# A change to a kernel

A Trainium2 kernel in Tile for eight cores. Each change is traced through the code before it is run; then its result is given, and at the end why.

## The inputs

From the reference program:

~~~python
D_MODEL = 2048
BATCH = 1
SEQ = 256
DEPTH = 1
PLE_DIM = 256
CONV_WIDTH = D_MODEL // 2
CONV_K = 3
HG_DK = 128
HG_DV = 128
HG_HEADS = (D_MODEL // 2) // HG_DV
CHUNK = 32
D_FF = ((8 * D_MODEL // 3 + 127) // 128) * 128
LN_EPS = 1e-5
RMS_EPS = 1e-6
ALPHA = (2.0 * DEPTH) ** 0.25
BETA = (8.0 * DEPTH) ** -0.25
MIX_SIZES = (CONV_WIDTH,) * 3 + (HG_HEADS * HG_DK,) * 2 + (HG_HEADS * HG_DV,) * 2 + (D_MODEL,) * 2
MIX_COLS = sum(MIX_SIZES)
kernel_name = "hybrid_conv_hgrn2_macaron_deepnorm"
_drawn_inputs = setup_float32
def setup_float32(seed: int = 0) -> dict:
    key = jax.random.key(0)
    ks = jax.random.split(key, 18)
    nrm = lambda k, shape, scale: jax.random.normal(k, shape, jnp.float32) * scale
    L = DEPTH
    return {
        "x": nrm(ks[0], (BATCH, SEQ, D_MODEL), 1.0),
        "p": nrm(ks[1], (L, BATCH, SEQ, PLE_DIM), 1.0),
        "ln_g": 1.0 + nrm(ks[2], (L, 4, D_MODEL), 0.02),
        "ln_b": nrm(ks[3], (L, 4, D_MODEL), 0.02),
        "ffn1_w_in": nrm(ks[4], (L, D_MODEL, 2 * D_FF), D_MODEL ** -0.5),
        "ffn1_w_out": nrm(ks[5], (L, D_FF, D_MODEL), BETA * D_FF ** -0.5),
        "mix_w_in": nrm(ks[6], (L, D_MODEL, MIX_COLS), D_MODEL ** -0.5),
        "conv_w": nrm(ks[7], (L, CONV_K, CONV_WIDTH), CONV_K ** -0.5),
        "hg_lower_bound": nrm(ks[8], (L + 1, HG_HEADS * HG_DK), 0.1),
        "hg_norm_w": 1.0 + nrm(ks[9], (L, HG_DV), 0.02),
        "branch_w_conv": nrm(ks[10], (L, CONV_WIDTH, D_MODEL), BETA * CONV_WIDTH ** -0.5),
        "branch_w_hgrn": nrm(ks[11], (L, HG_HEADS * HG_DV, D_MODEL), BETA * (HG_HEADS * HG_DV) ** -0.5),
        "mix_w_out": nrm(ks[12], (L, D_MODEL, D_MODEL), BETA * D_MODEL ** -0.5),
        "ffn2_w_in": nrm(ks[13], (L, D_MODEL, 2 * D_FF), D_MODEL ** -0.5),
        "ffn2_w_out": nrm(ks[14], (L, D_FF, D_MODEL), BETA * D_FF ** -0.5),
        "ple_w_gate": nrm(ks[15], (L, D_MODEL, D_MODEL), D_MODEL ** -0.5),
        "ple_w_proj": nrm(ks[16], (L, PLE_DIM, D_MODEL), BETA * PLE_DIM ** -0.5),
    }
def setup_float32(seed=0):
    import zlib
    import numpy as np
    out = dict(_drawn_inputs(seed))
    spreads = {}
    factors = {'hg_lower_bound': 8.0, 'hg_norm_w': 8.0}
    for name, (base, spread) in spreads.items():
        noise = np.random.default_rng([zlib.crc32(name.encode()), seed]).standard_normal(out[name].shape)
        drawn = base * np.exp(spread * noise) if base else spread * noise
        out[name] = __import__('jax').numpy.asarray(drawn.astype(out[name].dtype))
    for name, factor in factors.items():
        out[name] = (out[name] * factor).astype(out[name].dtype)
    return out
def setup_inputs():
    return {k: jnp.asarray(v).astype(jnp.bfloat16) for k, v in setup_float32(0).items()}
~~~

## The kernel

This version passes the check below.

~~~python
import numpy as np
import ml_dtypes
from concourse import mybir
import concourse.bass as bass
from concourse.kernels.custom_comms import mesh
S8 = ("core_a", "core_b", "hbm")
RG = [list(range(8))]
BF = mybir.dt.bfloat16
I32 = mybir.dt.int32
F32 = mybir.dt.float32
ACT = mybir.ActivationFunctionType
ALU = mybir.AluOpType
ALPHA = 2.0 ** 0.25
LN_EPS = 1e-5
RMS_EPS = 1e-6
FF = 688
KT = [128, 128, 128, 128, 128, 48]
def input_shard_spec():
    return {
        "ffn1_w_out": (None, S8, None),
        "ffn2_w_out": (None, S8, None),
        "conv_w": (None, None, S8),
        "hg_lower_bound": (None, S8),
        "branch_w_conv": (None, None, S8),
        "branch_w_hgrn": (None, None, S8),
        "mix_w_out": (None, S8, None),
        "ple_w_gate": (None, None, S8),
        "ple_w_proj": (None, None, S8),
    }
def _masks():
    s = np.arange(128)[:, None]
    t = np.arange(128)[None, :]
    out = np.zeros((128, 8, 128), np.float32)
    for l in range(7):
        m = 64 >> l
        out[:, l] = (s // (2 * m) == t // (2 * m)) & ((s // m) % 2 == 0) & ((t // m) % 2 == 1)
    out[:, 7] = s == t
    return out
def kernel(tc, ins, outs):
    nc = tc.nc
    PE, V, A, G, SP = nc.tensor, nc.vector, nc.scalar, nc.gpsimd, nc.sync
    pid = nc.sync.partition_id()
    sync_dep = mybir.DependencyInfo(mybir.DependencyClass.Sync, mybir.DependencyReason.DATA)
    order_dep = mybir.DependencyInfo(mybir.DependencyClass.NoSync, mybir.DependencyReason.DATA)
    masks_np = _masks().reshape(128, 1024).astype(ml_dtypes.bfloat16)
    ident_np = np.eye(128, dtype=np.float32).astype(ml_dtypes.bfloat16)
    masks_d = nc.inline_tensor(masks_np, name="gla_masks")
    ident_d = nc.inline_tensor(ident_np, name="ident_tbl")
    with tc.sbuf_pool(name="wts", bufs=1) as wp, tc.sbuf_pool(name="acts", bufs=1) as ap, \
            tc.sbuf_pool(name="work", bufs=2) as wk, tc.psum_pool(name="ps", bufs=8) as pp:
        def bank(dt=F32):
            return pp.tile([128, 512 if dt == F32 else 1024], dt, name="bank", tag="bank")
        chain = {}
        def mm_(bk, dst, lhsT, rhs, start, stop):
            i = PE.matmul(dst, lhsT, rhs, start=start, stop=stop)
            prev = chain.get(id(bk))
            if prev is not None:
                tc.add_manual_dep(i.ins, prev[1].ins.name, order_dep, reason="bank order")
            chain[id(bk)] = (bk, i)
        x_d = ins["x"][0]
        xraw, xload = [], []
        for h in range(2):
            xr = ap.tile([128, 2048], BF, name=f"xraw{h}", tag=f"xraw{h}")
            xload.append(SP.dma_start(out=xr[:], in_=x_d[h * 128:(h + 1) * 128, :]))
            xraw.append(xr)
        ident = ap.tile([128, 128], BF, name="ident")
        A.dma_start(out=ident[:], in_=ident_d[:, :])
        warm = bank()
        for _ in range(40):
            PE.matmul(warm[:, 0:128], ident[:], ident[:], start=True, stop=True)
        xor_ = wk.tile([32, 2048], BF, name="xor", tag="send")
        SP.dma_start(out=xor_[:], in_=x_d.rearrange("(h n) d -> h n d", h=2)[:, bass.ds(pid * 16, 16), :])
        masks = ap.tile([128, 8, 128], BF, name="masks")
        A.dma_start(out=masks[:].rearrange("p a b -> p (a b)"), in_=masks_d[:, :])
        issued = []
        def wload(out, in_):
            i = SP.dma_start(out=out, in_=in_)
            if len(issued) >= 4:
                tc.add_manual_dep(i.ins, issued[-4].ins.name, sync_dep, reason="load window")
            issued.append(i)
        def load_ffn(n, otags):
            w_in = ins[f"ffn{n}_w_in"][0]
            w_out = ins[f"ffn{n}_w_out"][0]
            win, wout = [], []
            for k in range(16):
                t = wp.tile([128, 1408], BF, name=f"win{n}_{k}", tag=f"win{k}")
                G.memset(t[:, 1392:1408], 0.0)
                wload(t[:, 0:704], w_in[k * 128:(k + 1) * 128, bass.ds(pid * FF, 704)])
                wload(t[:, 704:1392], w_in[k * 128:(k + 1) * 128, 5504:11008][:, bass.ds(pid * FF, FF)])
                win.append(t)
            for k in range(6):
                t = wp.tile([128, 2048], BF, name=f"wout{n}_{k}", tag=otags[k])
                if k == 5:
                    G.memset(t[:, :], 0.0)
                wload(t[:KT[k]], w_out[k * 128:k * 128 + KT[k], :])
                wout.append(t)
            return win, wout
        def load_mix():
            w = ins["mix_w_in"][0]
            res = {}
            secs = w[:, 0:7168].rearrange("p (s n) -> p s n", s=7)
            gat = w[:, 7168:11264].rearrange("p (s n) -> p s n", s=2)
            for nm, lo, hi in (("hg", 3, 7), ("cv", 0, 3), ("gt", 0, 2)):
                ts = []
                for k in range(16):
                    if k % 4 == 0:
                        c = 128 * (hi - lo) if nm != "gt" else 512
                        t = wp.tile([128, 4, c], BF, name=f"mix_{nm}{k // 4}", tag=f"mix_{nm}{k // 4}")
                    if nm == "gt":
                        src, d = gat[k * 128:(k + 1) * 128, :, bass.ds(pid * 256, 256)], 2
                    else:
                        src, d = secs[k * 128:(k + 1) * 128, lo:hi, bass.ds(pid * 128, 128)], hi - lo
                    wload(t[:, k % 4, :].rearrange("p (a b) -> p a b", a=d), src)
                    ts.append(t[:, k % 4, :])
                res[nm] = ts
            return res
        def load_rows(key, nk, cols, tag):
            per = 2048 // cols
            ts = []
            for i in range((nk + per - 1) // per):
                n = min(per, nk)
                t = wp.tile([128, n, cols], BF, name=f"w_{key}{i}", tag=tag[i])
                wload(t[:], ins[key][0, i * per * 128:(i * per + n) * 128, :].rearrange("(k p) n -> p k n", p=128))
                ts += [t[:, k, :] for k in range(n)]
            return ts
        ffn1 = load_ffn(1, [f"wout{k}" for k in range(6)])
        lng = ap.tile([128, 4, 16], F32, name="lng")
        lnb = ap.tile([128, 4, 16], F32, name="lnb")
        for key, dst in (("ln_g", lng), ("ln_b", lnb)):
            raw = ap.tile([64, 128], BF, name=f"raw_{key}")
            A.dma_start(out=raw[:], in_=ins[key][0].rearrange("l (j p) -> (l j) p", p=128))
            b = bank(BF)
            PE.transpose(b[:, 0:64], raw[:], ident[:64, :64])
            V.tensor_copy(dst[:].rearrange("p a b -> p (a b)"), b[:, 0:64])
        craw = ap.tile([6, 128], BF, name="craw")
        A.dma_start(out=craw[0:3, :], in_=ins["conv_w"][0])
        A.dma_start(out=craw[3:5, :], in_=ins["hg_lower_bound"][:, :])
        A.dma_start(out=craw[5:6, :], in_=ins["hg_norm_w"][:, :])
        cst = ap.tile([128, 8], F32, name="cst")
        b = bank(BF)
        PE.transpose(b[:, 0:6], craw[:], ident[:6, :6])
        V.tensor_copy(cst[:, 0:6], b[:, 0:6])
        normw = cst[:, 5:6]
        lbt = ap.tile([128, 4], F32, name="lbt")
        V.tensor_sub(lbt[:, 0:1], cst[:, 3:4], cst[:, 4:5])
        A.activation(lbt[:, 1:2], lbt[:, 0:1], ACT.Tanh, scale=0.5)
        V.tensor_scalar(lbt[:, 2:3], lbt[:, 1:2], 0.25, 0.75, op0=ALU.mult, op1=ALU.add)
        V.tensor_scalar(lbt[:, 3:4], lbt[:, 1:2], -0.25, 0.25, op0=ALU.mult, op1=ALU.add)
        fA, fB = lbt[:, 2:3], lbt[:, 3:4]
        epsr = ap.tile([128, 1], F32, name="epsr")
        V.memset(epsr[:], RMS_EPS)
        onesd = ap.tile([128, 128], F32, name="onesd")
        V.memset(onesd[:], 1.0 / 2048.0)
        onesr = ap.tile([128, 128], BF, name="onesr")
        V.memset(onesr[:], 1.0 / 128.0)
        xT = []
        for h in range(2):
            t = ap.tile([128, 16, 128], BF, name=f"xT{h}", tag=f"yall{h}")
            for q in range(2):
                b = bank(BF)
                for j in range(8):
                    PE.transpose(b[:, j * 128:(j + 1) * 128], xraw[h][:, (q * 8 + j) * 128:(q * 8 + j + 1) * 128], ident[:])
                dst = t[:, q * 8:(q + 1) * 8, :].rearrange("p a b -> p (a b)")
                (V.tensor_copy if q == 0 else A.copy)(dst, b[:])
            xT.append(t)
        ax = []
        b = bank(BF)
        for j in range(16):
            PE.transpose(b[:, j * 32:(j + 1) * 32], xor_[:, j * 128:(j + 1) * 128], ident[:32, :32])
        for h in range(2):
            t = ap.tile([128, 16, 16], F32, name=f"ax0_{h}")
            V.tensor_scalar(t[:], b[:, 0:512].rearrange("p (j h t) -> p j h t", j=16, h=2)[:, :, h, :], ALPHA, None, op0=ALU.mult)
            ax.append(t)
        mixw = load_mix()
        bwc = load_rows("branch_w_conv", 8, 256, ["wout0"])
        bwh = load_rows("branch_w_hgrn", 8, 256, ["wout1"])
        wmo = load_rows("mix_w_out", 2, 2048, ["wout2", "wout3"])
        ffn2 = load_ffn(2, ["mix_hg0", "mix_hg1", "mix_hg2", "mix_hg3", "mix_gt0", "mix_gt1"])
        wg = load_rows("ple_w_gate", 16, 256, ["mix_gt2", "mix_gt3"])
        wpj = load_rows("ple_w_proj", 2, 256, ["mix_cv0"])
        def evac(i, dst, src, scale=None):
            if i % 2 == 0:
                if scale is None:
                    V.tensor_copy(dst, src)
                else:
                    V.tensor_scalar(dst, src, scale, None, op0=ALU.mult)
            else:
                if scale is None:
                    A.copy(dst, src)
                else:
                    A.mul(dst, src, scale)
        def ffn_in(h, rhs, w):
            win, _ = w
            banks = [bank() for _ in range(3)]
            for k in range(16):
                for m in range(11):
                    g = m // 4
                    mm_(banks[g], banks[g][:, (m % 4) * 128:(m % 4 + 1) * 128], win[k][:, m * 128:(m + 1) * 128], rhs(k),
                        k == 0 and m % 4 == 0, k == 15 and m in (3, 7, 10))
            hT = ap.tile([128, 6, 128], BF, name="hT", tag=f"hT{h}")
            sa = wk.tile([128, 6, 128], F32, name="sa", tag="D")
            G.memset(hT[64:128, 5, :], 0.0)
            v3 = lambda t: t.rearrange("p (a b) -> p a b", b=128)
            A.activation(sa[:, 0:4, :].rearrange("p a b -> p (a b)"), banks[0][:], ACT.Silu)
            A.activation(sa[:, 4, :], banks[1][:, 0:128], ACT.Silu)
            A.activation(sa[0:64, 5, :], banks[1][0:64, 128:256], ACT.Silu)
            V.tensor_mul(hT[0:64, 0:3, :], sa[0:64, 0:3, :], v3(banks[1][64:128, 128:512]))
            V.tensor_mul(hT[64:128, 0:2, :], sa[64:128, 0:2, :], v3(banks[1][0:64, 256:512]))
            V.tensor_mul(hT[0:64, 3:6, :], sa[0:64, 3:6, :], v3(banks[2][64:128, 0:384]))
            V.tensor_mul(hT[64:128, 2:5, :], sa[64:128, 2:5, :], v3(banks[2][0:64, 0:384]))
            return hT
        def down(h, lhs, rhs, nk, scale=None):
            send = wk.tile([128, 8, 16, 16], BF, name="send", tag="send")
            for q in range(4):
                b = bank()
                for j in range(4):
                    for k in range(nk):
                        mm_(b, b[:, j * 128:(j + 1) * 128], lhs(k, q * 4 + j), rhs(k), k == 0, k == nk - 1)
                evac(q, send[:, :, q * 4:(q + 1) * 4, :].rearrange("p s j t -> p j s t"),
                     b[:].rearrange("p (j s t) -> p j s t", j=4, s=8), scale)
            return send
        def a2a(h, send, f):
            recv = wk.tile([128, 8, f], BF, name="recv", tag="D" if f == 256 else "recv32")
            mesh.tile_mesh_alltoall_device(tc, recv[:], send, replica_groups=RG, stream=f"s{h}")
            return recv
        def allgather(h, mine, f, tag):
            t = ap.tile([128, 8, f], BF, name="xall", tag=f"{tag}{h}")
            mesh.tile_mesh_allgather_device(tc, t[:], mine, "R p f -> S p R f", replica_groups=RG, stream=f"s{h}")
            return t
        def layernorm(h, y, li, last=False):
            A.activation(y[:, 1, :], y[:, 0, :], ACT.Square)
            st = wk.tile([128, 2, 16], F32, name="st")
            V.tensor_reduce(st[:], y[:].rearrange("p a (j t) -> p a t j", j=16), op=ALU.add, axis=mybir.AxisListType.X)
            b = bank()
            PE.matmul(b[:, 0:32], onesd[:], st[:].rearrange("p a t -> p (a t)"), start=True, stop=True)
            s2 = wk.tile([128, 4, 16], F32, name="s2")
            V.tensor_copy(s2[:, 0:2, :].rearrange("p a t -> p (a t)"), b[:, 0:32])
            V.tensor_mul(s2[:, 2, :], s2[:, 0, :], s2[:, 0, :])
            V.tensor_sub(s2[:, 3, :], s2[:, 1, :], s2[:, 2, :])
            V.tensor_scalar(s2[:, 1, :], s2[:, 3, :], LN_EPS, None, op0=ALU.add)
            v_, r_, t_ = s2[:, 1, :], s2[:, 3, :], s2[:, 2, :]
            V.tensor_scalar(t_.bitcast(I32), v_.bitcast(I32), 1, None, op0=ALU.logical_shift_right)
            V.tensor_scalar(r_.bitcast(I32), t_.bitcast(I32), -1.0, float(0x5F3759DF), op0=ALU.mult, op1=ALU.add)
            for _ in range(3):
                V.scalar_tensor_tensor(t_, r_, -0.5, r_, op0=ALU.mult, op1=ALU.mult)
                V.tensor_mul(t_, t_, v_)
                V.scalar_tensor_tensor(r_, t_, 1.5, r_, op0=ALU.add, op1=ALU.mult)
            y3 = y[:, 0, :].rearrange("p (j t) -> p j t", j=16)
            bc = lambda v: v.unsqueeze(1).to_broadcast([128, 16, 16])
            bj = lambda v: v.unsqueeze(2).to_broadcast([128, 16, 16])
            yn = wk.tile([128, 16, 16], F32, name="yn")
            V.tensor_sub(yn[:], y3, bc(s2[:, 0, :]))
            V.tensor_mul(yn[:], yn[:], bc(s2[:, 3, :]))
            V.tensor_mul(yn[:], yn[:], bj(lng[:, li, :]))
            yb = wk.tile([128, 16, 16], BF, name="yb")
            V.tensor_tensor(yb[:], yn[:], bj(lnb[:, li, :]), op=ALU.add)
            if last:
                return yb, None
            a = ap.tile([128, 16, 16], F32, name=f"ax{li}_{h}", tag=f"axn{h}{li % 2}")
            G.tensor_add(a[:], yn[:], bj(lnb[:, li, :]))
            G.tensor_scalar(a[:], a[:], ALPHA, None, op0=ALU.mult)
            return yb, a
        def reduce_ln(h, recv, scale, axh, li):
            r2 = wk.tile([128, 1024], BF, name="r2", tag="E")
            rv = recv[:].rearrange("p r f -> p (r f)")
            V.tensor_add(r2[:], rv[:, 0:1024], rv[:, 1024:2048])
            r1 = wk.tile([128, 512], F32, name="r1", tag="Kd")
            V.tensor_add(r1[:], r2[:, 0:512], r2[:, 512:1024])
            r0 = wk.tile([128, 256], F32, name="r0")
            V.tensor_add(r0[:], r1[:, 0:256], r1[:, 256:512])
            y = wk.tile([128, 2, 256], F32, name="y", tag="Qd")
            V.scalar_tensor_tensor(y[:, 0, :], r0[:], scale, axh[:].rearrange("p j t -> p (j t)"), op0=ALU.mult, op1=ALU.add)
            return layernorm(h, y, li)
        def xrhs(t):
            return lambda j: t[:, :, j * 16:(j + 1) * 16]
        def ffn(li, w, xs, axs):
            hs, sends = [], []
            for h in range(2):
                hT = ffn_in(h, xs[h], w)
                sends.append(down(h, lambda k, j: w[1][k][:, j * 128:(j + 1) * 128],
                                  lambda k, hT=hT: hT[:, k, :], 6))
            return finish(sends, 0.5, axs, li)
        def finish(sends, scale, axs, li):
            xs, axn = [], []
            for h in range(2):
                recv = a2a(h, sends[h][:].rearrange("p s j t -> p s (j t)"), 256)
                yb, a = reduce_ln(h, recv, scale, axs[h], li)
                xs.append(xrhs(allgather(h, yb[:].rearrange("p j t -> p (j t)"), 256, "xall")))
                axn.append(a)
            return xs, axn
        xs, axs = ffn(0, ffn1, [lambda j: xT[0][:, j, :], lambda j: xT[1][:, j, :]], ax)
        praw = ap.tile([128, 2, 256], BF, name="praw")
        A.dma_start(out=praw[:], in_=ins["p"][0, 0].rearrange("(h t) c -> t h c", h=2))
        pT = ap.tile([128, 2, 2, 128], BF, name="pT")
        b = bank(BF)
        for h in range(2):
            for c in range(2):
                PE.transpose(b[:, (h * 2 + c) * 128:(h * 2 + c + 1) * 128], praw[:, h, c * 128:(c + 1) * 128], ident[:])
        V.tensor_copy(pT[:].rearrange("p a b c -> p (a b c)"), b[:, 0:512])
        state = {}
        def mix(h, x):
            b0, b1, b2 = bank(), bank(), bank()
            for nm, bk, n in (("hg", b0, 4), ("cv", b1, 3), ("gt", b2, 4)):
                for k in range(16):
                    wt = mixw[nm][k]
                    for m in range(n):
                        mm_(bk, bk[:, m * 128:(m + 1) * 128], wt[:, m * 128:(m + 1) * 128], x(k), k == 0 and m == 0, k == 15 and m == n - 1)
            ysend = wk.tile([128, 2, 128], BF, name="ysend")
            vT = wk.tile([128, 128], BF, name="vT")
            A.copy(vT[:], b0[:, 256:384])
            th = wk.tile([128, 128], F32, name="th")
            A.activation(th[:], b0[:, 128:256], ACT.Tanh, scale=0.5)
            q = wk.tile([128, 128], BF, name="q")
            A.activation(q[:], b0[:, 0:128], ACT.Silu)
            sg = wk.tile([128, 128], F32, name="sg")
            A.activation(sg[:], b0[:, 384:512], ACT.Silu)
            lf = wk.tile([128, 128], F32, name="lf")
            A.activation(lf[:], th[:], ACT.Ln, scale=fB, bias=fA)
            k_ = wk.tile([128, 128], BF, name="k_")
            fBn = lbn
            V.tensor_scalar(k_[:], th[:], fBn, fB, op0=ALU.mult, op1=ALU.add)
            cum = wk.tile([128, 128], F32, name="cum")
            V.tensor_tensor_scan(cum[:], lf[:], lf[:], 0.0, op0=ALU.add, op1=ALU.bypass)
            D = wk.tile([128, 8, 128], F32, name="D")
            for l in range(7):
                m = 64 >> l
                cv = cum[:].rearrange("p (n w) -> p n w", w=2 * m)
                ref = cv[:, :, m - 1:m].to_broadcast([128, 64 // m, 2 * m])
                eng = G if l in (1, 3, 5) else V
                eng.tensor_tensor(D[:, l, :].rearrange("p (n w) -> p n w", w=2 * m), cv, ref, op=ALU.subtract)
            if h == 0:
                G.tensor_tensor(D[:, 7, :], cum[:], cum[:, 127:128].to_broadcast([128, 128]), op=ALU.subtract)
            else:
                G.tensor_copy(D[:, 7, :], cum[:])
            Df = D[:].rearrange("p a b -> p (a b)")
            V.scalar_tensor_tensor(Df, Df, -1.0, Df, op0=ALU.mult, op1=ALU.min)
            E = wk.tile([128, 8, 128], BF, name="E")
            A.activation(E[:].rearrange("p a b -> p (a b)"), Df, ACT.Exp)
            Kd = wk.tile([128, 8, 128], BF, name="Kd")
            Qd = wk.tile([128, 8, 128], BF, name="Qd")
            V.tensor_mul(Kd[:], E[:], k_[:].unsqueeze(1).to_broadcast([128, 8, 128]))
            V.tensor_mul(Qd[:], E[:], q[:].unsqueeze(1).to_broadcast([128, 8, 128]))
            tb = bank(BF)
            PE.transpose(tb[:, 0:128], vT[:], ident[:])
            v = ap.tile([128, 128], BF, name=f"v{h}")
            A.copy(v[:], tb[:, 0:128])
            s0, s1 = bank(), bank()
            for l in range(7):
                sb = s0 if l < 4 else s1
                mm_(sb, sb[:, (l % 4) * 128:(l % 4 + 1) * 128], Kd[:, l, :], Qd[:, l, :], True, True)
            mm_(s1, s1[:, 384:512], k_[:], q[:], True, True)
            SM = wk.tile([128, 8, 128], BF, name="SM")
            V.tensor_mul(SM[:, 0:4, :].rearrange("p a b -> p (a b)"), s0[:], masks[:, 0:4, :].rearrange("p a b -> p (a b)"))
            V.tensor_mul(SM[:, 4:8, :].rearrange("p a b -> p (a b)"), s1[:], masks[:, 4:8, :].rearrange("p a b -> p (a b)"))
            ob = bank()
            if h == 0:
                kx = ap.tile([128, 128], BF, name="kx")
                G.tensor_copy(kx[:], Kd[:, 7, :])
                state["kx"], state["v"] = kx, v
            else:
                mm_(ob, ob[:, 128:256], state["kx"][:], Qd[:, 7, :], True, True)
                SX = wk.tile([128, 128], BF, name="SX")
                A.copy(SX[:], ob[:, 128:256])
            for l in range(8):
                mm_(ob, ob[:, 0:128], v[:], SM[:, l, :], l == 0, l == 7 and h == 0)
            if h == 1:
                mm_(ob, ob[:, 0:128], state["v"][:], SX[:], False, True)
            o2 = wk.tile([128, 128], BF, name="o2")
            A.activation(o2[:], ob[:, 0:128], ACT.Square)
            mm_(ob, ob[:, 256:384], onesr[:], o2[:], True, True)
            rs = wk.tile([128, 128], F32, name="rs")
            A.activation(rs[:], ob[:, 256:384], ACT.Ln, bias=epsr[:])
            A.activation(rs[:], rs[:], ACT.Exp, scale=-0.5)
            on = wk.tile([128, 128], F32, name="on", tag="cum")
            V.scalar_tensor_tensor(on[:], ob[:, 0:128], normw, sg[:], op0=ALU.mult, op1=ALU.mult)
            V.tensor_mul(ysend[:, 1, :], on[:], rs[:])
            cc = wk.tile([128, 128], F32, name="cc", tag="lf")
            A.copy(cc[:], b1[:, 128:256])
            u = ap.tile([128, 130], F32, name=f"u{h}")
            if h == 0:
                V.memset(u[:, 0:2], 0.0)
            else:
                V.tensor_copy(u[:, 0:2], state["u"][:, 128:130])
            state["u"] = u
            V.tensor_mul(u[:, 2:130], cc[:], b1[:, 256:384])
            cvt = wk.tile([128, 128], F32, name="cvt", tag="th")
            V.tensor_scalar(cvt[:], u[:, 2:130], cst[:, 2:3], None, op0=ALU.mult)
            V.scalar_tensor_tensor(cvt[:], u[:, 1:129], cst[:, 1:2], cvt[:], op0=ALU.mult, op1=ALU.add)
            V.scalar_tensor_tensor(cvt[:], u[:, 0:128], cst[:, 0:1], cvt[:], op0=ALU.mult, op1=ALU.add)
            V.tensor_mul(ysend[:, 0, :], cvt[:], b1[:, 0:128])
            tg = wk.tile([128, 4, 128], F32, name="tg")
            A.activation(tg[:].rearrange("p a b -> p (a b)"), b2[:], ACT.Tanh, scale=0.5)
            return ysend, tg
        lbn_t = ap.tile([128, 1], F32, name="lbn")
        V.tensor_scalar(lbn_t[:], fB, -1.0, None, op0=ALU.mult)
        lbn = lbn_t[:]
        mids = [mix(h, xs[h]) for h in range(2)]
        sends = []
        for h in range(2):
            ysend, tg = mids[h]
            ya = allgather(h, ysend[:].rearrange("p a b -> p (a b)"), 256, "yall")
            b = bank()
            for g, wt in ((0, bwc), (1, bwh)):
                for jj in range(2):
                    for r in range(8):
                        mm_(b, b[:, (g * 2 + jj) * 128:(g * 2 + jj + 1) * 128], wt[r][:, jj * 128:(jj + 1) * 128],
                            ya[:, r, g * 128:(g + 1) * 128], r == 0, r == 7)
            mm = wk.tile([128, 512], F32, name="mm", tag="SM")
            V.scalar_tensor_tensor(mm[:], tg[:].rearrange("p a b -> p (a b)"), 1.0, b[:], op0=ALU.add, op1=ALU.mult)
            mg = wk.tile([128, 2, 128], BF, name="mg")
            V.tensor_add(mg[:].rearrange("p a b -> p (a b)"), mm[:, 0:256], mm[:, 256:512])
            sends.append(down(h, lambda k, j: wmo[k][:, j * 128:(j + 1) * 128], lambda k, mg=mg: mg[:, k, :], 2, 0.5))
        xs, axs = finish(sends, 1.0, axs, 1)
        xs, axs = ffn(2, ffn2, xs, axs)
        out = outs[0][0]
        for h in range(2):
            b = bank()
            for jj in range(2):
                for c in range(2):
                    mm_(b, b[:, jj * 128:(jj + 1) * 128], wpj[c][:, jj * 128:(jj + 1) * 128], pT[:, h, c, :], c == 0, c == 1)
            pj = wk.tile([128, 256], F32, name="pj", tag="r0")
            V.tensor_scalar(pj[:], b[:, 0:256], 0.5, None, op0=ALU.mult)
            b = bank()
            for jj in range(2):
                for j in range(16):
                    mm_(b, b[:, jj * 128:(jj + 1) * 128], wg[j][:, jj * 128:(jj + 1) * 128], xs[h](j), j == 0, j == 15)
            tp = wk.tile([128, 256], F32, name="tp", tag="yn")
            A.activation(tp[:], b[:, 0:256], ACT.Tanh, scale=0.5)
            ps = wk.tile([128, 8, 2, 16], BF, name="ps")
            for jj in range(2):
                sl = slice(jj * 128, (jj + 1) * 128)
                V.scalar_tensor_tensor(ps[:, :, jj, :], tp[:, sl].rearrange("p (s t) -> p s t", s=8), 1.0,
                                       pj[:, sl].rearrange("p (s t) -> p s t", s=8), op0=ALU.add, op1=ALU.mult)
            recv = a2a(h, ps[:].rearrange("p s j t -> p s (j t)"), 32)
            y = wk.tile([128, 2, 256], F32, name="y", tag="Qd")
            V.tensor_add(y[:, 0, :], recv[:].rearrange("p r f -> p (r f)"), axs[h][:].rearrange("p j t -> p (j t)"))
            yb, _ = layernorm(h, y, 3, last=True)
            fo = wk.tile([16, 2048], BF, name="fo", tag="send")
            for q in range(2):
                b = bank(BF)
                for j in range(8):
                    PE.transpose(b[:16, j * 128:(j + 1) * 128], yb[:, q * 8 + j, :], ident[:])
                evac(q, fo[:, q * 1024:(q + 1) * 1024], b[:16, :])
            fall = ap.tile([128, 2048], BF, name=f"fall{h}", tag=f"xraw{h}")
            mesh.tile_mesh_allgather_device(tc, fall[:], fo[:], "R p f -> S (R p) f", replica_groups=RG, stream=f"s{h}")
            SP.dma_start(out=out[h * 128:(h + 1) * 128, :], in_=fall[:])
~~~

## The check

Each version is built for the chip and then run in the instruction-level simulator with its race detector on. The run must end, and the outputs must be finite and agree with the reference within bounds. A version can fail by a data race, a semaphore race, a deadlock, NaN or inf, wrong values, a read of memory that it has not written, or a refusal by the build. The simulator fills memory that was never written with NaN and refuses most reads of bytes that still belong to an earlier tile. Tile gives a tile its slot at its first write; tiles of one tag take their slots in the order in which the code first writes them, while other ready work may be reordered; a deadlock over slots is found when the kernel is built. The race detector takes semaphore waits and drains, with what follows from them, as order. Queue order serves between TensorE's matmuls and transposes, except in the row-tile case below; on another engine it does not order a compute instruction's write after an earlier compute instruction's read, whatever the distance. It also counts as data races, when nothing orders them, two engines on one PSUM bank and 32-partition quadrant, reads included; two matmuls from different row tiles of one tiling mode into one bank and quadrant; and two Pool instructions in which different Q7 cores both read or both write the same 16 partitions, the cores being counted from each operand's start partition. A wait on an engine's compute instruction covers its earlier compute instructions. Most reads of SBUF or PSUM bytes last written under another tensor's name are refused, padding included.

## Change 1, to the kernel above

~~~diff
--- before.py
+++ after.py
@@ -14,6 +14,7 @@
 LN_EPS = 1e-5
 RMS_EPS = 1e-6
 FF = 688
+WINDOW = 1300000
 KT = [128, 128, 128, 128, 128, 48]
 def input_shard_spec():
     return {
@@ -73,28 +74,40 @@
         masks = ap.tile([128, 8, 128], BF, name="masks")
         A.dma_start(out=masks[:].rearrange("p a b -> p (a b)"), in_=masks_d[:, :])
         issued = []
-        def wload(out, in_):
+        def wload(out, in_, nbytes):
             i = SP.dma_start(out=out, in_=in_)
-            if len(issued) >= 4:
-                tc.add_manual_dep(i.ins, issued[-4].ins.name, sync_dep, reason="load window")
-            issued.append(i)
+            acc = 0
+            for prev, n in reversed(issued):
+                acc += n
+                if acc + nbytes > WINDOW:
+                    tc.add_manual_dep(i.ins, prev.ins.name, sync_dep, reason="load window")
+                    break
+            issued.append((i, nbytes))
+        wins = []
+        for k in range(16):
+            t = wp.tile([128, 1408], BF, name=f"win{k}")
+            V.memset(t[:, 1392:1408], 0.0)
+            wins.append(t)
+        hTs = []
+        for h in range(2):
+            t = ap.tile([128, 6, 128], BF, name=f"hT{h}")
+            V.memset(t[64:128, 5, :], 0.0)
+            hTs.append(t)
         def load_ffn(n, otags):
             w_in = ins[f"ffn{n}_w_in"][0]
             w_out = ins[f"ffn{n}_w_out"][0]
-            win, wout = [], []
+            wout = []
             for k in range(16):
-                t = wp.tile([128, 1408], BF, name=f"win{n}_{k}", tag=f"win{k}")
-                G.memset(t[:, 1392:1408], 0.0)
-                wload(t[:, 0:704], w_in[k * 128:(k + 1) * 128, bass.ds(pid * FF, 704)])
-                wload(t[:, 704:1392], w_in[k * 128:(k + 1) * 128, 5504:11008][:, bass.ds(pid * FF, FF)])
-                win.append(t)
+                t = wins[k]
+                wload(t[:, 0:704], w_in[k * 128:(k + 1) * 128, bass.ds(pid * FF, 704)], 128 * 1408)
+                wload(t[:, 704:1392], w_in[k * 128:(k + 1) * 128, 5504:11008][:, bass.ds(pid * FF, FF)], 128 * 1376)
             for k in range(6):
                 t = wp.tile([128, 2048], BF, name=f"wout{n}_{k}", tag=otags[k])
-                if k == 5:
-                    G.memset(t[:, :], 0.0)
-                wload(t[:KT[k]], w_out[k * 128:k * 128 + KT[k], :])
+                if k == 5 and n == 1:
+                    V.memset(t[:, :], 0.0)
+                wload(t[:KT[k]], w_out[k * 128:k * 128 + KT[k], :], KT[k] * 4096)
                 wout.append(t)
-            return win, wout
+            return wins, wout
         def load_mix():
             w = ins["mix_w_in"][0]
             res = {}
@@ -110,7 +123,7 @@
                         src, d = gat[k * 128:(k + 1) * 128, :, bass.ds(pid * 256, 256)], 2
                     else:
                         src, d = secs[k * 128:(k + 1) * 128, lo:hi, bass.ds(pid * 128, 128)], hi - lo
-                    wload(t[:, k % 4, :].rearrange("p (a b) -> p a b", a=d), src)
+                    wload(t[:, k % 4, :].rearrange("p (a b) -> p a b", a=d), src, 128 * c * (2 if nm == "gt" else 4))
                     ts.append(t[:, k % 4, :])
                 res[nm] = ts
             return res
@@ -120,7 +133,7 @@
             for i in range((nk + per - 1) // per):
                 n = min(per, nk)
                 t = wp.tile([128, n, cols], BF, name=f"w_{key}{i}", tag=tag[i])
-                wload(t[:], ins[key][0, i * per * 128:(i * per + n) * 128, :].rearrange("(k p) n -> p k n", p=128))
+                wload(t[:], ins[key][0, i * per * 128:(i * per + n) * 128, :].rearrange("(k p) n -> p k n", p=128), n * 128 * cols * 2)
                 ts += [t[:, k, :] for k in range(n)]
             return ts
         ffn1 = load_ffn(1, [f"wout{k}" for k in range(6)])
@@ -132,6 +145,8 @@
             b = bank(BF)
             PE.transpose(b[:, 0:64], raw[:], ident[:64, :64])
             V.tensor_copy(dst[:].rearrange("p a b -> p (a b)"), b[:, 0:64])
+        lnba = ap.tile([128, 4, 16], F32, name="lnba")
+        V.tensor_scalar(lnba[:], lnb[:], ALPHA, None, op0=ALU.mult)
         craw = ap.tile([6, 128], BF, name="craw")
         A.dma_start(out=craw[0:3, :], in_=ins["conv_w"][0])
         A.dma_start(out=craw[3:5, :], in_=ins["hg_lower_bound"][:, :])
@@ -197,9 +212,8 @@
                     g = m // 4
                     mm_(banks[g], banks[g][:, (m % 4) * 128:(m % 4 + 1) * 128], win[k][:, m * 128:(m + 1) * 128], rhs(k),
                         k == 0 and m % 4 == 0, k == 15 and m in (3, 7, 10))
-            hT = ap.tile([128, 6, 128], BF, name="hT", tag=f"hT{h}")
+            hT = hTs[h]
             sa = wk.tile([128, 6, 128], F32, name="sa", tag="D")
-            G.memset(hT[64:128, 5, :], 0.0)
             v3 = lambda t: t.rearrange("p (a b) -> p a b", b=128)
             A.activation(sa[:, 0:4, :].rearrange("p a b -> p (a b)"), banks[0][:], ACT.Silu)
             A.activation(sa[:, 4, :], banks[1][:, 0:128], ACT.Silu)
@@ -234,37 +248,35 @@
             b = bank()
             PE.matmul(b[:, 0:32], onesd[:], st[:].rearrange("p a t -> p (a t)"), start=True, stop=True)
             s2 = wk.tile([128, 4, 16], F32, name="s2")
-            V.tensor_copy(s2[:, 0:2, :].rearrange("p a t -> p (a t)"), b[:, 0:32])
-            V.tensor_mul(s2[:, 2, :], s2[:, 0, :], s2[:, 0, :])
-            V.tensor_sub(s2[:, 3, :], s2[:, 1, :], s2[:, 2, :])
-            V.tensor_scalar(s2[:, 1, :], s2[:, 3, :], LN_EPS, None, op0=ALU.add)
-            v_, r_, t_ = s2[:, 1, :], s2[:, 3, :], s2[:, 2, :]
-            V.tensor_scalar(t_.bitcast(I32), v_.bitcast(I32), 1, None, op0=ALU.logical_shift_right)
-            V.tensor_scalar(r_.bitcast(I32), t_.bitcast(I32), -1.0, float(0x5F3759DF), op0=ALU.mult, op1=ALU.add)
-            for _ in range(3):
-                V.scalar_tensor_tensor(t_, r_, -0.5, r_, op0=ALU.mult, op1=ALU.mult)
-                V.tensor_mul(t_, t_, v_)
-                V.scalar_tensor_tensor(r_, t_, 1.5, r_, op0=ALU.add, op1=ALU.mult)
+            mean, v_, r_, t_ = (s2[:, i, :] for i in range(4))
+            V.tensor_copy(mean, b[:, 0:16])
+            V.scalar_tensor_tensor(t_, b[:, 0:16], -1.0, mean, op0=ALU.mult, op1=ALU.mult)
+            V.scalar_tensor_tensor(v_, b[:, 16:32], LN_EPS, t_, op0=ALU.add, op1=ALU.add)
+            V.tensor_scalar(r_.bitcast(I32), v_.bitcast(I32), -0.5, float(0x5F3759DF), op0=ALU.mult, op1=ALU.add)
             y3 = y[:, 0, :].rearrange("p (j t) -> p j t", j=16)
             bc = lambda v: v.unsqueeze(1).to_broadcast([128, 16, 16])
             bj = lambda v: v.unsqueeze(2).to_broadcast([128, 16, 16])
             yn = wk.tile([128, 16, 16], F32, name="yn")
-            V.tensor_sub(yn[:], y3, bc(s2[:, 0, :]))
-            V.tensor_mul(yn[:], yn[:], bc(s2[:, 3, :]))
-            V.tensor_mul(yn[:], yn[:], bj(lng[:, li, :]))
+            V.tensor_sub(yn[:], y3, bc(mean))
+            for i in range(2):
+                V.scalar_tensor_tensor(t_, r_, -0.5, r_, op0=ALU.mult, op1=ALU.mult)
+                V.tensor_mul(t_, t_, v_)
+                V.scalar_tensor_tensor(r_, t_, 1.5, r_, op0=ALU.add, op1=ALU.mult)
+                if i == 0:
+                    V.tensor_mul(yn[:], yn[:], bj(lng[:, li, :]))
+            V.tensor_mul(yn[:], yn[:], bc(r_))
             yb = wk.tile([128, 16, 16], BF, name="yb")
             V.tensor_tensor(yb[:], yn[:], bj(lnb[:, li, :]), op=ALU.add)
             if last:
                 return yb, None
             a = ap.tile([128, 16, 16], F32, name=f"ax{li}_{h}", tag=f"axn{h}{li % 2}")
-            G.tensor_add(a[:], yn[:], bj(lnb[:, li, :]))
-            G.tensor_scalar(a[:], a[:], ALPHA, None, op0=ALU.mult)
+            V.scalar_tensor_tensor(a[:], yn[:], ALPHA, bj(lnba[:, li, :]), op0=ALU.mult, op1=ALU.add)
             return yb, a
         def reduce_ln(h, recv, scale, axh, li):
             r2 = wk.tile([128, 1024], BF, name="r2", tag="E")
             rv = recv[:].rearrange("p r f -> p (r f)")
             V.tensor_add(r2[:], rv[:, 0:1024], rv[:, 1024:2048])
-            r1 = wk.tile([128, 512], F32, name="r1", tag="Kd")
+            r1 = wk.tile([128, 512], BF, name="r1", tag="Kd")
             V.tensor_add(r1[:], r2[:, 0:512], r2[:, 512:1024])
             r0 = wk.tile([128, 256], F32, name="r0")
             V.tensor_add(r0[:], r1[:, 0:256], r1[:, 256:512])
@@ -326,12 +338,11 @@
                 m = 64 >> l
                 cv = cum[:].rearrange("p (n w) -> p n w", w=2 * m)
                 ref = cv[:, :, m - 1:m].to_broadcast([128, 64 // m, 2 * m])
-                eng = G if l in (1, 3, 5) else V
-                eng.tensor_tensor(D[:, l, :].rearrange("p (n w) -> p n w", w=2 * m), cv, ref, op=ALU.subtract)
+                V.tensor_tensor(D[:, l, :].rearrange("p (n w) -> p n w", w=2 * m), cv, ref, op=ALU.subtract)
             if h == 0:
-                G.tensor_tensor(D[:, 7, :], cum[:], cum[:, 127:128].to_broadcast([128, 128]), op=ALU.subtract)
+                V.tensor_tensor(D[:, 7, :], cum[:], cum[:, 127:128].to_broadcast([128, 128]), op=ALU.subtract)
             else:
-                G.tensor_copy(D[:, 7, :], cum[:])
+                A.copy(D[:, 7, :], cum[:])
             Df = D[:].rearrange("p a b -> p (a b)")
             V.scalar_tensor_tensor(Df, Df, -1.0, Df, op0=ALU.mult, op1=ALU.min)
             E = wk.tile([128, 8, 128], BF, name="E")
@@ -355,7 +366,7 @@
             ob = bank()
             if h == 0:
                 kx = ap.tile([128, 128], BF, name="kx")
-                G.tensor_copy(kx[:], Kd[:, 7, :])
+                A.copy(kx[:], Kd[:, 7, :])
                 state["kx"], state["v"] = kx, v
             else:
                 mm_(ob, ob[:, 128:256], state["kx"][:], Qd[:, 7, :], True, True)
~~~

### Trace

1. The hunks, in order.
   - `WINDOW = 1300000` is a new constant.
   - `wload` takes `nbytes` and makes one load wait on the earlier load whose bytes overflow the window.
   - `wins` (16 tiles of [128, 1408]) and `hTs` (two tiles) are created once, with memsets on V.
   - `load_ffn` writes `wins[k]` in place of a fresh tile tagged `win{k}`. The zeroing of `wout[5]` now needs `n == 1`.
   - The `load_mix` and `load_rows` calls pass byte counts.
   - `lnba` is new.
   - `ffn_in` takes `hTs[h]` and loses its memset.
   - The layer norm uses a shorter variance path, two Newton rounds and a fused `a`.
   - `r1` becomes BF.
   - In `mix`, the D subtractions move to V, while the D copy and the `kx` copy move to A.

2. Byte counts and window. A `win` load of 704 columns is 128*1408 = 180224 bytes, and one of 688 columns is 176128. A full `wout` load is 128*4096 = 524288 and the last is 48*4096 = 196608. A mix load is 131072 for "hg" and "gt" (128*512*2) and 98304 for "cv". In "hg", `c` is 512 and the factor is 4, giving 262144. That is double the bytes written if 4 stands for bytes per element, but only pacing depends on it. For `load_rows`, 8*128*256*2 and 1*128*2048*2 are both 524288. These numbers alone break nothing.

3. Lifetime of `wins`. Does one tile serve both feed-forward layers in the right order? The order of the code matters here: `ffn1 = load_ffn(1, ...)`, then `mixw`, `bwc`, `bwh`, `wmo`, `ffn2 = load_ffn(2, ...)`, `wg`, `wpj`, and only later `xs, axs = ffn(0, ffn1, ...)`. Both loads are written before the first reader.

4. In the old code, `win2_k` was a separate tile under tag `win{k}`. Its slot came free only after every accessor of `win1_k` was done, including matmuls written further down. That slot wait was the only thing holding the second load back, and it went with the removed `tag=f"win{k}"`.

5. In the new code, k = 0 writes `wins[0][:, 0:704]` from `ffn1_w_in` and later the same bytes of the same tile from `ffn2_w_in`. Dependencies come from the tile's access history, in code order. The second load is therefore a write after a write, and the reads in `ffn_in(0, ...)`, `win[k][:, m * 128:(m + 1) * 128]`, come after it. They depend on the second load. The same holds for k = 8 and k = 15. At best, layer 1 would multiply by layer 2's weights, which would give wrong values. Whether the program gets that far depends on what the second load waits for.

6. What does the first `win` load of `load_ffn(2)` wait for? Walking `reversed(issued)` with nbytes = 180224:
   - second `wmo` load: 524288 + 180224 = 704512, under 1300000;
   - first `wmo` load: 1048576 + 180224 = 1228800, under;
   - `bwh` load: 1572864 + 180224 = 1753088, over.

   `tc.add_manual_dep(i.ins, prev.ins.name, sync_dep, ...)` therefore ties it to the `bwh` load.

7. What does the `bwh` load wait for? `load_rows("branch_w_hgrn", 8, 256, ["wout1"])` takes tag `wout1` in a pool with `bufs=1`. That slot is held by `wout1_1`, the k = 1 output weight of layer 1. It is freed after its last accessor, the matmuls of `down` in `ffn(0, ...)`, for both halves.

8. What do those matmuls wait for? Their moving operand is `hT[:, k, :]`. It is written from the PSUM banks that `ffn_in` fills from `wins[0..15]`. By step 5 those matmuls need the second load of `wins[0]`. The cycle is: second load of `wins[0]` -> `bwh` load -> slot `wout1` -> `down` of layer 1 -> `ffn_in` of layer 1 -> second load of `wins[0]`.

9. Can reordering open the cycle? Every edge is a data dependency, a slot release or the manual sync dependency, so no order of ready work removes one. The window also cannot skip `bwh`, because the sum in step 6 is fixed. The second-half load `t[:, 704:1392]` sums 180224 + 176128 + 1048576 = 1404928 by the first `wmo` load. It therefore waits on that load, which needs slot `wout2`, and it closes a like cycle.

10. `wout2_5`. With `n == 2` the memset is skipped, and tag `mix_gt1` gives the tile a slot last written as `mix_gt1`. Only 48 rows are loaded, while `w[1][k][:, j * 128:(j + 1) * 128]` reads all 128. Rows 48 to 127 would still belong to the mix tile, so the simulator would refuse that read. This is a second certain fault, but it lies in the third phase, after the cycle.

11. `hTs`. Rows 64 to 127 of column block 5 are zeroed once, and the later writes cover `[0:64, 3:6]` and `[64:128, 2:5]`, which leaves that block alone. Both layers use them in code order, so the tracked dependencies suffice. The V memset of `wins[k][:, 1392:1408]` stays intact because the loads stop at 1392.

12. Layer norm. `mean, v_, r_, t_` are rows 0 to 3 of `s2`. `t_` = -mean*mean, and `v_` = E[y^2] + eps - mean^2. Each `scalar_tensor_tensor` has one PSUM input, `b`, so the limit of one PSUM tensor input for VectorE that the Trainium skill gives in its PSUM page holds. The seed multiplies the integer bits by -0.5 and adds 0x5F3759DF in fp32. Its rounding is tiny against the seed's own error, and two Newton rounds reach a relative error near 5e-6. The order (y - mean)*g*r + b is unchanged in value. `lnba` is written before any layer norm and gives ALPHA*b for `a`.

13. `r1` in BF adds one bf16 rounding beside that of `r2`, and the tag `Kd` slot is already large enough. The moves of the D slices to V and the copies to A use SBUF operands only. `A.copy(kx[:], Kd[:, 7, :])` reads a tile that V wrote, which is tracked.

14. Ranking. The cycle of step 8 holds on every schedule and is met when the kernel is built, before any value exists. The swapped weights of step 5 and the stale rows of step 10 would come later. The forecast is a deadlock found at the build.

Verdict before the run: it deadlocks (chance of passing: 2 in 100).

### Result

The version deadlocked.

~~~text
concourse.bass_interp.DeadlockException: Deadlock detected!
Tile w_branch_w_conv0_396 (needed by I-397, InstDMACopy from kernel.py::78) is waiting for a slot of tag 'wout0' of pool 'wts' (bufs=1); all of that tag's slots are held by wout1_0_227.
Tile w_branch_w_hgrn0_398 (needed by I-399, InstDMACopy from kernel.py::78) is waiting for a slot of tag 'wout1' of pool 'wts' (bufs=1); all of that tag's slots are held by wout1_1_229.
If the tiles on a line above must be live at the same time, raise bufs= for their tag or give some of them another tag.
Core 0, ins I-401, InstDMACopy from kernel.py::78 deadlocked waiting for instruction I-397, InstDMACopy from kernel.py::78 to complete in instruction I-401
Core 0, ins I-403, InstDMACopy from kernel.py::78 deadlocked waiting for instruction I-399, InstDMACopy from kernel.py::78 to complete in instruction I-403
Core 0, ins I-408, InstDMACopy from kernel.py::78 deadlocked waiting for instruction I-403, InstDMACopy from kernels/tile_own_64
~~~

## Trying a fix

Steps 3 to 8 found it: `w_branch_w_hgrn0_398` (I-399) waits for `wout1`, held by `wout1_1_229`. With `wins` kept shared, the repair must record layer 2's `win` loads after layer 1's reads; moving the calls does so. Step 10's unzeroed rows also need their memset again for `n == 2`.

~~~diff
--- before.py
+++ after.py
@@ -104,5 +104,5 @@
             for k in range(6):
                 t = wp.tile([128, 2048], BF, name=f"wout{n}_{k}", tag=otags[k])
-                if k == 5 and n == 1:
+                if k == 5:
                     V.memset(t[:, :], 0.0)
                 wload(t[:KT[k]], w_out[k * 128:k * 128 + KT[k], :], KT[k] * 4096)
@@ -191,7 +191,4 @@
         bwh = load_rows("branch_w_hgrn", 8, 256, ["wout1"])
         wmo = load_rows("mix_w_out", 2, 2048, ["wout2", "wout3"])
-        ffn2 = load_ffn(2, ["mix_hg0", "mix_hg1", "mix_hg2", "mix_hg3", "mix_gt0", "mix_gt1"])
-        wg = load_rows("ple_w_gate", 16, 256, ["mix_gt2", "mix_gt3"])
-        wpj = load_rows("ple_w_proj", 2, 256, ["mix_cv0"])
         def evac(i, dst, src, scale=None):
             if i % 2 == 0:
@@ -302,4 +299,7 @@
             return xs, axn
         xs, axs = ffn(0, ffn1, [lambda j: xT[0][:, j, :], lambda j: xT[1][:, j, :]], ax)
+        ffn2 = load_ffn(2, ["mix_hg0", "mix_hg1", "mix_hg2", "mix_hg3", "mix_gt0", "mix_gt1"])
+        wg = load_rows("ple_w_gate", 16, 256, ["mix_gt2", "mix_gt3"])
+        wpj = load_rows("ple_w_proj", 2, 256, ["mix_cv0"])
         praw = ap.tile([128, 2, 256], BF, name="praw")
         A.dma_start(out=praw[:], in_=ins["p"][0, 0].rearrange("(h t) c -> t h c", h=2))
~~~

Layer 1 now reads its own weights, and the reloads wait for those reads, so the cycle is open. The window edges still point backwards in code order. The restored memset covers rows 48 to 127 before the 48-row load. No tile is added, so the space total is unchanged. The remaining risks are the two-round layer norm, the extra bf16 rounding in `r1`, and the later place of the loads among the collectives. Chance of passing: 85 in 100.

The patched version passed the check.

The pass confirms that recording layer 2's loads after `ffn(0, ...)` opens the cycle; the patched version was not run on a chip. It cures the fault. It gives up the early place of the layer 2 loads in the code and one part of the change, the skipped zeroing for `n == 2`. No run tested that memset alone. Fresh tiles tagged `win{k}` in `load_ffn`, each with its own memset of columns 1392 to 1407, should be another mend, at the price of the shared `wins`; that form was not run with this change.

## Why change 1 failed

The rule is that Tile takes dependencies from a tile's access history in code order: a read belongs to the last write recorded before it. Before the change, a separate tile per layer kept layer 1's reads on layer 1's weights whatever the place of `load_ffn(2, ...)`, because the second tile took the slot after the first one's last reader.

The second fault has its own rule: a reused slot carries no zeros over. Where a load fills 48 of 128 rows and the matmul reads all of them, the other rows of each new tile must be written before the matmul, with finite values where `hT` is zero, as here. The unconditional memset did that with zeros.

On a chip. The build stops while the instructions are being ordered, so no program exists and nothing reaches a chip.

The trace in hindsight. The forecast was right, by the true cause. Steps 3 and 5 to 8 decided it: shared `wins`, code order, the window reaching the `branch_w_hgrn` load, and slot `wout1`.

Step 4 is false in "the only thing holding the second load back": in the old code `issued[-4]` also tied the first second-layer `win` load to the `branch_w_conv` load, which needs slot `wout0` and so waits for `down` of layer 1. Step 2 gives 98304 for a "cv" load, which is the bytes moved; the count passed is 128*384*4 = 196608, doubled as in "hg". Neither touches the forecast.

The result agrees with step 9, that reordering cannot open the cycle. The second fault, step 10's unwritten rows 48 to 127 of `wout2_5`, was not reached by the failing run; the patched version zeroes them again, so no run shows that fault by itself. The patched version's pass bears out steps 11 to 13: the shared `hTs`, the shorter layer norm and `r1` in BF stay within the check.

To carry over. When per-layer tiles under one tag are merged into one tile, check that each later reload is written in the code after the last read of the earlier contents, and follow what that reload waits for back through slots and manual dependencies.
